# A change to a kernel

A Trainium2 kernel in raw Bass. Each change is traced through the code before it is run; then its result is given, and at the end why.

## The inputs

From the reference program:

~~~python
D_MODEL = 1024
BATCH = 1
SEQ = 512
DEPTH = 1
N_HEADS = 8
HEAD_DIM = 64
ATTN_WIDTH = N_HEADS * HEAD_DIM
KV_LATENT = 128
IDX_HEADS = 4
IDX_DIM = 32
TOPK_MAX = 256
Q_BLOCK = 128
ATTN_SCALE = HEAD_DIM ** -0.5
IDX_W_SCALE = (IDX_HEADS ** -0.5) * (IDX_DIM ** -0.5)
POOL_WINDOWS = (2, 4, 8, 16)
POOL_GROUPS = 4
POOL_GROUP_DIM = 128
POOL_WIDTH = POOL_GROUPS * POOL_GROUP_DIM
N_EXPERTS = 32
TOP_K = 4
D_FF = D_MODEL // 2
MOE_BLOCK = 512
SWIGLU_LIMIT = 7.0
SWIGLU_ALPHA = 1.702
RMS_EPS = 1e-6
COL_WIDTHS = (ATTN_WIDTH, KV_LATENT, IDX_HEADS * IDX_DIM, IDX_DIM, IDX_HEADS, POOL_WIDTH, D_MODEL, D_MODEL)
IN_WIDTH = sum(COL_WIDTHS)
SPLIT_OFFSETS = tuple(int(v) for v in np.cumsum(COL_WIDTHS)[:-1])
kernel_name = 'hybrid_dsa_pool_moe_adaln'
_drawn_inputs = setup_inputs
def setup_inputs(seed: int = 0) -> dict:
    key = jax.random.key(seed)
    ks = jax.random.split(key, 24)
    f32 = jnp.float32
    nrm = lambda k, shp, s: jax.random.normal(k, shp, f32) * s
    D = D_MODEL
    return {
        'x': nrm(ks[0], (BATCH, SEQ, D), 1.0),
        'c': nrm(ks[1], (BATCH, D), 1.0),
        'norm1_g': 1.0 + nrm(ks[2], (DEPTH, D), 0.05),
        'norm2_g': 1.0 + nrm(ks[3], (DEPTH, D), 0.05),
        'w_ada': nrm(ks[4], (DEPTH, D, 6 * D), 0.5 * D ** -0.5),
        'b_ada': nrm(ks[5], (DEPTH, 6 * D), 0.02),
        'w_in': nrm(ks[6], (DEPTH, D, IN_WIDTH), D ** -0.5),
        'kv_norm_g': 1.0 + nrm(ks[7], (DEPTH, KV_LATENT), 0.05),
        'w_uk': nrm(ks[8], (DEPTH, KV_LATENT, N_HEADS, HEAD_DIM), HEAD_DIM ** -0.5),
        'w_uv': nrm(ks[9], (DEPTH, KV_LATENT, N_HEADS, HEAD_DIM), KV_LATENT ** -0.5),
        'w_pool': nrm(ks[10], (DEPTH, POOL_GROUPS, POOL_GROUP_DIM, POOL_GROUP_DIM), POOL_GROUP_DIM ** -0.5),
        'pool_scale': 1.0 + nrm(ks[11], (DEPTH, POOL_WIDTH), 0.1),
        'w_a_up': nrm(ks[12], (DEPTH, ATTN_WIDTH, D), ATTN_WIDTH ** -0.5),
        'w_b_up': nrm(ks[13], (DEPTH, POOL_WIDTH, D), POOL_WIDTH ** -0.5),
        'w_out': nrm(ks[14], (DEPTH, D, D), D ** -0.5),
        'w_router': nrm(ks[15], (DEPTH, D, N_EXPERTS), D ** -0.5),
        'b_router': nrm(ks[16], (DEPTH, N_EXPERTS), 0.01),
        'w_gu': nrm(ks[17], (DEPTH, N_EXPERTS, D, 2 * D_FF), D ** -0.5),
        'b_gu': nrm(ks[18], (DEPTH, N_EXPERTS, 2 * D_FF), 0.02),
        'w_down': nrm(ks[19], (DEPTH, N_EXPERTS, D_FF, D), D_FF ** -0.5),
        'b_down': nrm(ks[20], (DEPTH, N_EXPERTS, D), 0.02),
        'final_g': 1.0 + nrm(ks[21], (D,), 0.05),
    }
def setup_inputs(seed=0):
    import zlib
    import numpy as np
    out = dict(_drawn_inputs(seed))
    spreads = {}
    factors = {'norm1_g': 2.991,
     'kv_norm_g': 4.879,
     'b_router': 11.006,
     'b_gu': 8.0,
     'b_down': 23.288,
     'norm2_g': 2.769}
    for name, (base, spread) in spreads.items():
        noise = np.random.default_rng([zlib.crc32(name.encode()), seed]).standard_normal(out[name].shape)
        drawn = base * np.exp(spread * noise) if base else spread * noise
        out[name] = __import__('jax').numpy.asarray(drawn.astype(out[name].dtype))
    for name, factor in factors.items():
        out[name] = (out[name] * factor).astype(out[name].dtype)
    return out
~~~

## The kernel

This version passes the check below. Parts that the changes do not touch are left out, as marked.

~~~python
# ... lines 1 to 3 stand in the diff
from concourse.alu_op_type import AluOpType as ALU
F32 = mybir.dt.float32
BF16 = mybir.dt.bfloat16
F32R = mybir.dt.float32r
U32 = mybir.dt.uint32
ACT = mybir.ActivationFunctionType
AX = mybir.AxisListType
P = 128
T, D = 512, 1024
C = T // P
KD = D // P
H, HD = 8, 64
# ... lines 16 to 22 left out
NE, TOPK, DFF = 32, 4, 512
KF = DFF // P
LIMIT, ALPHA, EPS = 7.0, 1.702, 1e-6
# ... lines 26 to 35 left out
HIDDEN = -1e30
NOWHERE = 4096.0
# ... lines 38 to 46 stand in the diff
    ctx = ExitStack()
    with ctx:
        def sb(name, shape, dt=F32):
            return ctx.enter_context(nc.sbuf_tensor(name, shape, dt))
        def sem(name):
            return ctx.enter_context(nc.semaphore(name))
        h2_dram = nc.dram_tensor("h2_rows", (T, HX), F32).ap()
# ... lines 54 to 56 left out
        mix = sb("mix", [P, 4096])
# ... lines 58 to 80 left out
        wr = sb("wr", [P, KD, NE])
# ... lines 82 to 84 left out
        nm1 = sb("nm1", [P, C])
        mask = sb("mask", [P, C, NE])
# ... lines 87 to 93 stand in the diff
        cmax = sb("cmax", [P, 1])
# ... lines 95 to 99 left out
        ps = ctx.enter_context(nc.psum_tensor("ps", [P, 8, CH], F32))
# ... lines 101 to 104 left out
        parts.enter_context(nc.sbuf_tensor("parts_gap", [P, 4096], F32))
        h_lo = parts.enter_context(nc.sbuf_tensor("h_lo", [P, KD, T], F32R))
        parts.close()
        X = sb("X", [P, C, D])
        ring3 = sb("ring3", [P, 4096])
        ring = [ring012[:, 0, :], ring012[:, 1, :], ring012[:, 2, :], ring3[:, :]]
        early = ExitStack()
        hT = early.enter_context(nc.sbuf_tensor("hT", [P, KD, T], F32))
        area_b = early.enter_context(nc.sbuf_tensor("area_b", [P, 4096], F32))
# ... lines 114 to 121 stand in the diff
        qT = area_b[:, 2048:4096].rearrange("p (g t) -> p g t", g=PG)
        dT = qT
        h2 = area_a[:, :].rearrange("p (c d) -> p c d", c=C)
# ... lines 125 to 132 left out
        A2b = attn[:, 1024:2048]
        sh2b = attn[:, 2048:3072]
# ... lines 135 to 150 left out
        ss3, rstd3, ss4, rstd4 = (col[:, 32 + 4 * i:36 + 4 * i] for i in range(4))
# ... lines 152 to 155 left out
        OHE = 4
# ... lines 157 to 160 left out
        braw = T3[0:3 * NE, 0:2, :].rearrange("p a t -> p (a t)")
        bres = uvp[0:3 * NE, :, :].rearrange("p a t -> p (a t)")
# ... lines 163 to 169 stand in the diff
        actT = attn[:, 1536:1536 + KF * slots].rearrange("p (k s) -> p k s", k=KF)
# ... lines 171 to 194 left out
        before = [None if n < FR else max(m for m in range(n) if slot_of[m] == slot_of[n])
                  for n in range(len(PIECES))]
# ... lines 197 to 239 left out
        for ch in range(C):
# ... lines 241 to 249 left out
        def bank(kind, i=0):
            return ps[:, number[kind, i] % 8, :]
        piece_in = [sem(f"piece_in{i}") for i in range(4)]
# ... lines 253 to 263 left out
        uk_in, uv_in, pool_in, wr_in, bg_in = (sem("uk_in"), sem("uv_in"), sem("pool_in"),
                                               sem("wr_in"), sem("bg_in"))
        brow_in, row_out, rows_in, g2_in = sem("brow_in"), sem("row_out"), sem("rows_in"), sem("g2_in")
        h2_out, wt_out, zero_out = sem("h2_out"), sem("wt_out"), sem("zero_out")
# ... lines 268 to 276 left out
        ss3_ok, h2_ok = sem("ss3_ok"), sem("h2_ok")
        nm_ok, ex_ok, wt_ok = sem("nm_ok"), sem("ex_ok"), sem("wt_ok")
        iug_ok, ius_ok, wc_ok = sem("iug_ok"), sem("ius_ok"), sem("wc_ok")
        pool_steps, dve_steps = sem("pool_steps"), sem("dve_steps")
        up_ok, prod_ok = sem("up_ok"), sem("prod_ok")
        mask_ok, oh_ok, oh_used, idx_ok = sem("mask_ok"), sem("oh_ok"), sem("oh_used"), sem("idx_ok")
        b3_ok = sem("b3_ok")
# ... lines 284 to 294 stand in the diff
        ov_tx, ov_xt, ov_gu, ov_gt, ov_th, ov_av = (sem("ov_" + n) for n in
                                                    ("tx", "xt", "gu", "gt", "th", "av"))
        ov_ta, ov_at, ov_dn, ov_y, ov_add = (sem("ov_" + n) for n in ("ta", "at", "dn", "y", "add"))
        ov_rk, ov_i1, ov_up, ov_wc = (sem("ov_" + n) for n in ("rk", "i1", "up", "wc"))
# ... lines 299 to 303 left out
        def rows(dram):
            return dram.rearrange("(c p) d -> p c d", p=P)
# ... lines 306 to 320 stand in the diff
        BLOCKS = [(kind, m) for kind, count in (("q", 4), ("pool", PG), ("gb", KD), ("ga", KD)) for m in range(count)]
        block_no = {kb: n for n, kb in enumerate(BLOCKS)}
# ... lines 323 to 344 left out
        def turned(b):
            return ps[:, b, :].rearrange("p (k s) -> p k s", k=4)[:, :, 0:slots]
        block = ctx.enter_context(nc.Block())
        @block.sync
        def _(sp):
# ... lines 350 to 354 left out
            def used(n):
                kind, i, _ = PIECES[n]
                if kind == "a":
                    sp.wait_ge(acc_ok, i + 1)
                elif kind in ("wb", "wa"):
                    sp.wait_ge(u_lo_ok, KD if kind == "wb" else 2 * KD)
                elif kind in ("q", "pool", "gb", "ga"):
                    sp.wait_ge(b_lo_ok, block_no[LAST_JOB[kind, i]] + 1)
                else:
                    sp.wait_ge(job_done, number[LAST_JOB[kind, i]] + 1)
            for n, (kind, i, src) in enumerate(PIECES):
                if n >= FR:
                    used(before[n])
                sp.dma_start(piece(kind, i), src).then_inc(piece_in[slot_of[n]], 16)
# ... lines 369 to 400 stand in the diff
                load_rest(i * 2, 0)
# ... lines 402 to 404 left out
            sp.wait_ge(job_done, number["rout", C - 1] + 1)
            sp.dma_start(bdn, b_down[0].rearrange("e (a n) -> e a n", a=2)).then_inc(bd_in, 16)
            sp.dma_start(fgb, spread(final_g)).then_inc(fg_in, 16)
            most = sp.value_load(cmaxi[0:1, 0:1], min_val=0, max_val=T)
            with sp.If(most > slots):
# ... lines 410 to 417 stand in the diff
            for ch in range(C):
                sp.wait_ge(res_ok, ch + 1)
                sp.dma_start(rows(out[0])[:, ch, :], res[:, ch, :]).then_inc(out_done, 16)
            sp.wait_ge(out_done, 16 * C)
        @block.gpsimd
        def _(pool):
            chain = [0]
            def link(ins):
                chain[0] += 1
                ins.then_inc(pool_chain, 1)
                pool.wait_ge(pool_chain, chain[0])
# ... lines 429 to 465 left out
            for h in range(H):
                at = HD * (h % 2)
# ... lines 468 to 480 left out
            for g, w in enumerate(WINDOWS):
# ... lines 482 to 486 left out
                while span < w:
                    dst = win[:, n % 2, :]
# ... lines 489 to 494 left out
                nc.gpsimd.tensor_tensor(dT[:, g, :], dT[:, g, :], apad[:, g, PAD:PAD + T],
                                        ALU.subtract).then_inc(d_ok, 1)
# ... lines 497 to 504 left out
            pool.wait_ge(job_done, number["V", C - 1] + 1)
# ... lines 506 to 511 stand in the diff
            link(nc.gpsimd.tensor_copy(b3[2 * NE:3 * NE, :], bres[2 * NE:3 * NE, :]))
            link(nc.gpsimd.tensor_tensor(braw[2 * NE:3 * NE, :], bres[2 * NE:3 * NE, :],
                                         b3[2 * NE:3 * NE, :], ALU.subtract))
            nc.gpsimd.tensor_copy(b3[2 * NE:3 * NE, :], braw[2 * NE:3 * NE, :]).then_inc(b3_ok, 1)
# ... lines 516 to 521 left out
            pool.wait_ge(by_vec, emptied[number["row", 11]])
# ... lines 523 to 527 left out
            pool.dma_start(sh2b, spread(ada_dram[1])).then_inc(rows_in, 16)
            pool.dma_start(A2b, spread(ada_dram[2])).then_inc(rows_in, 16)
# ... lines 530 to 532 left out
            for ch in range(C):
                pool.wait_ge(h2_ok, ch + 1)
                pool.dma_start(rows(h2_dram)[:, ch, 0:D], h2[:, ch, :]).then_inc(h2_out, 16)
# ... lines 536 to 542 stand in the diff
                                        in_offset=bass.IndirectOffsetOnAxis(ap=iug[0:slots, b:b + 1], axis=0),
                                        bounds_check=last_row, oob_is_err=False).then_inc(done, 16)
            def scatter(b, which, done):
                pool.indirect_dma_start(out=y_dram, in_=Y[0:slots, b, :], in_offset=None,
                                        out_offset=bass.IndirectOffsetOnAxis(ap=which, axis=0),
                                        bounds_check=last_row, oob_is_err=False,
                                        compute_op=ALU.add).then_inc(done, 16)
            pool.wait_ge(h2_out, 16 * C)
            pool.wait_ge(wt_out, 16)
# ... lines 552 to 602 left out
        def _(act):
            chain = [0]
            def link(ins):
                chain[0] += 1
                ins.then_inc(act_chain, 1)
                act.wait_ge(act_chain, chain[0])
# ... lines 609 to 619 left out
            for ch in range(C):
                nc.scalar.activation(xn[:, ch, :], X[:, ch, :], ACT.Copy,
                                     scale=rstd[:, ch:ch + 1]).then_inc(xn_ok, 1)
# ... lines 623 to 688 left out
            for g in range(NGR):
# ... lines 690 to 709 left out
                if g == 0:
                    for i in range(PG):
                        nc.scalar.activation(zT[:, i, :], job("z", i), ACT.Copy,
                                             scale=svT[:, 24 + i:25 + i]).then_inc(by_act, 1)
# ... lines 714 to 725 left out
            for m in range(KD):
                src = job("ga", m)
                if m >= 2:
                    act.wait_ge(by_vec, emptied[number["A", m - 2]])
# ... lines 730 to 743 stand in the diff
                buffer_free(act, ("merged", k))
                nc.scalar.activation(merged_part(k, 0), mT[:, k, :], ACT.Copy)
                nc.scalar.activation(w_out_part(k, 0), piece("wo", 0)[:, k, :], ACT.Copy).then_inc(o_hi_ok, 1)
            def h2T_copy(ch):
                for half in range(2):
                    nc.scalar.activation(h2T[:, 4 * half:4 * half + 4, ch * P:(ch + 1) * P],
                                         job("h2T", 2 * ch + half).rearrange("p (k t) -> p k t", k=4),
                                         ACT.Copy).then_inc(by_act, 1)
            def logits(ch):
                act.wait_ge(wr_in, 32)
# ... lines 754 to 768 left out
            for ch in range(C):
# ... lines 770 to 776 stand in the diff
            def rows_high(e):
# ... lines 778 to 817 stand in the diff
                    with act.Fori(0, NE) as e:
# ... lines 819 to 826 stand in the diff
            act.wait_ge(ss_ok, 1)
# ... lines 828 to 834 left out
        def _(dve):
            chain = [0]
            def link(ins):
                chain[0] += 1
                ins.then_inc(dve_chain, 1)
                dve.wait_ge(dve_chain, chain[0])
# ... lines 841 to 931 left out
            def ada_rows(j):
                r, half = (j - 4) // 2, (j - 4) % 2
                row = small[32 * r:32 * r + 1, 1536 * half:1536 * half + CH]
                v.tensor_tensor(row, job("row", j)[32 * r:32 * r + 1, :], row, ALU.add).then_inc(by_vec, 1)
# ... lines 936 to 955 left out
            def up_low(kind, m):
                dve.wait_ge(u_hi_ok, (KD if kind == "A" else 0) + m + 1)
                at = buffer_of((kind, m))
# ... lines 959 to 1010 left out
            for m in range(KD):
# ... lines 1012 to 1021 left out
                v.tensor_tensor(mT[:, m, :], mT[:, m, :], t, ALU.add).then_inc(by_vec, 1)
                if m < KD - 2:
                    up_low("A", m + 1)
            for k in range(1, KD):
# ... lines 1026 to 1043 stand in the diff
                t = relu[:, ch % 2, :]
                link(v.scalar_tensor_tensor(out=t, in0=b_, scalar=0.5, in1=g1b[:, sl], op0=ALU.mult,
                                            op1=ALU.mult))
                v.tensor_tensor(X[:, ch, sl], X[:, ch, sl], t, ALU.add).then_inc(by_vec, 1)
# ... lines 1048 to 1061 left out
            v.tensor_scalar(nm1[:, :], m8[:, :, 0], -1.0, None, ALU.mult).then_inc(nm_ok, 1)
# ... lines 1063 to 1069 left out
            def token_softmax():
                dve.wait_ge(ex_ok, C)
                link(v.tensor_tensor(wts[:, :, :], ex[:, :, :], mask[:, :, :], ALU.mult))
                link(v.reduce_sum(sm[:, 0, :], wts[:, :, :], axis=AX.X))
# ... lines 1074 to 1081 stand in the diff
                                        scalar=1.0, in1=mask[:, :, :], op0=ALU.add, op1=ALU.mult))
            v.tensor_copy(cmaxi[:, :], cmax[:, :])
            v.tensor_scalar(rankm[:, :, :], rankm[:, :, :], -1.0, None, ALU.add).then_inc(by_vec, 1)
            dve.wait_ge(by_vec, emptied[number["rank", 0]])
            def rows_low(e):
                dve.wait_ge(xh_ok, e + 1)
                for half in range(2):
# ... lines 1089 to 1097 stand in the diff
                link(v.tensor_scalar(ixa[:, 1, lo:lo + n], b_[:, :, 0], float(P), None, ALU.mult))
                link(v.tensor_tensor(ixa[:, 1, lo:lo + n], b_[:, :, 1], ixa[:, 1, lo:lo + n], ALU.add))
                return v.tensor_tensor(idx[:, lo:lo + n], ixa[:, 0, lo:lo + n], ixa[:, 1, lo:lo + n], ALU.add)
            for g in range(NE // OHE):
# ... lines 1102 to 1110 left out
                if g == 1:
# ... lines 1112 to 1124 stand in the diff
                dve.wait_ge(dn_done, e + 1)
                dve.wait_ge(wc_ok, e + 1)
                if reused:
                    dve.wait_ge(y_added, e * 16 - 16)
                for half in range(2):
                    sl = slice(half * CH, (half + 1) * CH)
                    last = v.scalar_tensor_tensor(out=Y[0:slots, b, sl], in0=ps[0:slots, 2 + half, :],
# ... lines 1132 to 1170 stand in the diff
                with dve.Fori(0, OVER) as r:
                    v.tensor_scalar(rankm[:, :, :], rankm[:, :, :], -float(slots), None, ALU.add).then_inc(ov_rk, 1)
                    dve.wait_ge(ov_rk, r + 1)
                    dve.sem_inc(dve_steps, 1)
                    with dve.Fori(0, NE) as e:
# ... lines 1176 to 1184 left out
                        v.tensor_scalar(ixa[:, 1, 0:1], b_[:, 0:1], float(P), None, ALU.mult).then_inc(ov_i1, 1)
                        dve.wait_ge(ov_i1, n * 2 + 1)
# ... lines 1187 to 1203 stand in the diff
                            sl = slice(half * CH, (half + 1) * CH)
                            last = v.scalar_tensor_tensor(out=Y[0:slots, 0, sl], in0=ps[0:slots, 2 + half, :],
# ... lines 1206 to 1230 left out
        def _(pe):
            mm = nc.tensor.matmul
# ... lines 1233 to 1252 left out
            for i in range(8):
# ... lines 1254 to 1256 left out
                for k in range(4):
                    at = (4 * half + k) * P
# ... lines 1259 to 1361 left out
            def branch(kind, m):
# ... lines 1363 to 1365 left out
                at = buffer_of((kind, m))
# ... lines 1367 to 1378 left out
            def h2_turn(ch):
                pe.wait_ge(h2_ok, ch + 1)
                for half in range(2):
                    b_ = start("h2T", 2 * ch + half)
                    for k in range(4):
                        at = (4 * half + k) * P
# ... lines 1385 to 1427 left out
            def turn_rows(b, done):
# ... lines 1429 to 1431 left out
                last.then_inc(done, 1)
            def biases(e, half):
# ... lines 1434 to 1453 stand in the diff
                for e in range(g * OHE, (g + 1) * OHE):
                    b_ = bank("ix", min(g, 1))
                    at = 3 * (e if g == 0 else e - OHE)
# ... lines 1457 to 1465 left out
            pe.wait_ge(xg_in[0], 16)
# ... lines 1467 to 1476 stand in the diff
                for k in range(KF):
                    last = nc.tensor.transpose(ps[:, 6, k * P:k * P + slots], av[:, k * P:(k + 1) * P],
                                               ident[0:slots, 0:slots])
                last.then_inc(done, 1)
            def down(w, done):
                for half in range(2):
                    for k in range(KF):
# ... lines 1484 to 1504 stand in the diff
            expert(1, 1, 0)
# ... lines 1506 to 1509 left out
            pe.wait_ge(wt_ok, 1)
            for ch in range(C):
# ... lines 1512 to 1521 stand in the diff
                    with pe.Fori(0, NE) as e:
# ... lines 1523 to 1527 left out
                        pe.wait_ge(ov_xg, n * 16 + 16)
# ... lines 1529 to 1536 stand in the diff
                        down(down_w[0], ov_dn)
# ... lines 1538 to 1564 left out
~~~

## The check

Each version is built for the chip and then run in the instruction-level simulator with its race detector on. The run must end, and the outputs must be finite and agree with the reference within bounds. A version can fail by a data race, a semaphore race, a deadlock, NaN or inf, wrong values, a read of memory that it has not written, or a refusal by the build. The simulator fills memory that was never written with NaN and refuses most reads of bytes that still belong to an earlier tile.

## Change 1, to the kernel above

~~~diff
--- before.py
+++ after.py
@@ -1,3 +1,4 @@
+import math
 from contextlib import ExitStack
 import concourse.bass as bass
 from concourse import mybir
@@ -38,9 +39,11 @@
 SLOTS = 96
 HX = D + NE
 CH = 512
-GK = 2
-GP = KD // GK
+HK = KD // 2
+KFR = 2
 NG = 4
+SEQ = KD + KFR
+SIG_MAX = 1.0 / (1.0 + math.exp(-ALPHA * LIMIT))
 def trunk(nc, x, c, norm1_g, norm2_g, w_ada, b_ada, w_in, kv_norm_g, w_uk, w_uv, w_pool, pool_scale,
           w_a_up, w_b_up, w_out, w_router, b_router, w_gu, b_gu, w_down, b_down, final_g, out,
           slots=SLOTS):
@@ -87,7 +90,6 @@
         maskh = sb("maskh", [P, C, NE], BF16)
         sm = sb("sm", [P, 2, C])
         wts = sb("wts", [P, C, NE])
-        wth = sb("wth", [P, C, NE])
         rankm = sb("rankm", [P, C, NE])
         ixa = sb("ixa", [P, 2, NE])
         idx = sb("idx", [P, NE], U32)
@@ -114,8 +116,9 @@
         area_a = early.enter_context(nc.sbuf_tensor("area_a", [P, 4096], F32))
         early.close()
         late = sb("late", [P, 4, T])
-        xhl = sb("xhl", [P, 2, KD, P], F32R)[:, :, :, 0:slots]
-        whl = sb("whl", [P, NG, 2, GK, CH], F32R)
+        xhl = sb("xhl", [P, 2, KD, slots], F32R)
+        ahl = sb("ahl", [P, 2, KFR, slots], F32R)
+        whl = sb("whl", [P, NG, 2, D], F32R)
         q_latT = hT
         xn = area_a[:, :].rearrange("p (c d) -> p c d", c=C)
         zT = area_b[:, 0:2048].rearrange("p (g t) -> p g t", g=PG)
@@ -163,7 +166,6 @@
         XG = apad[:, :, :].rearrange("p g t -> p (g t)").rearrange("p (b d) -> p b d", b=2)
         xgT = mix[:, 0:KD * slots].rearrange("p (k s) -> p k s", k=KD)
         Y = mix[:, 1024:3072].rearrange("p (b d) -> p b d", b=2)
-        gt = mix[0:slots, 3072:3584]
         up1 = mix[0:slots, 3584:4096]
         th = attn[0:slots, 512:1024]
         av = attn[0:slots, 1024:1536]
@@ -284,11 +286,12 @@
         act_chain, dve_chain, pool_chain = sem("act_chain"), sem("dve_chain"), sem("pool_chain")
         xg_in = [sem("xg_in0"), sem("xg_in1")]
         tx_done = sem("tx_done")
-        gt_ok, th_ok, av_ok = sem("gt_ok"), sem("th_ok"), sem("av_ok")
+        th_ok, av_ok = sem("th_ok"), sem("av_ok")
         hi_ok, lo_ok = sem("hi_ok"), sem("lo_ok")
         granule_used = sem("granule_used")
         xh_ok, xl_ok = sem("xh_ok"), sem("xl_ok")
         ta_done, actT_ok, dn_done, y_ok = sem("ta_done"), sem("actT_ok"), sem("dn_done"), sem("y_ok")
+        ah_ok, al_ok = sem("ah_ok"), sem("al_ok")
         y_added = sem("y_added")
         ov_go, ov_w, ov_oh, ov_ix, ov_idx, ov_xg = (sem("ov_" + n) for n in
                                                     ("go", "w", "oh", "ix", "idx", "xg"))
@@ -306,15 +309,27 @@
         def spread(row, n=D):
             return row.rearrange("(o n) -> o n", o=1).broadcast_to([P, n])
         def expert_pieces(e):
-            gu = w_gu[0, bass.ds(e, 1), :, :].rearrange("a (k p) n -> p (a k) n", p=P)
-            dn = w_down[0, bass.ds(e, 1), :, :].rearrange("a (k p) n -> p (a k) n", p=P)
-            return gu[:, :, 0:DFF], gu[:, :, DFF:2 * DFF], dn
+            gu = w_gu[0, bass.ds(e, 1), :, :].rearrange("a (p k) n -> p (a k n)", k=KD)
+            dn = w_down[0, bass.ds(e, 1), :, :].rearrange("a (p k) n -> p (a k n)", k=KF)
+            return gu[:, 0:HK * D], gu[:, HK * D:KD * D], dn
         SG, SU, SD = FR - 1, slot_of[NFP - 3], (slot_of[NFP - 2], slot_of[NFP - 1])
-        gate_w, up_w = (ring[s].rearrange("p (k n) -> p k n", k=KD) for s in (SG, SU))
+        gu_w = [ring[s].rearrange("p (k n) -> p k n", k=HK) for s in (SG, SU)]
         down_w = [ring[s].rearrange("p (k n) -> p k n", k=KF) for s in SD]
         front_of = [slot_of.count(s) for s in range(FR)]
         def came(eng, slot, n):
             eng.wait_ge(piece_in[slot], n * 16 + 16 * (front_of[slot] + 1))
+        def up_at(e, i):
+            return i if isinstance(e, int) and e == 0 else e * SEQ - KFR + i
+        def down_at(e, i):
+            if isinstance(e, int) and e == NE - 1:
+                return NE * SEQ - KFR + i
+            return e * SEQ + SEQ - KFR + KD + i
+        def up_buffer(e, parity, i):
+            return up_at(e if isinstance(e, int) else 2 + parity, i) % NG
+        def down_buffer(e, parity, i):
+            return down_at(e if isinstance(e, int) else 2 + parity, i) % NG
+        def gu_part(i):
+            return gu_w[i // HK][:, i % HK, :]
         def front_came(eng, kind, i=0):
             n = place[kind, i]
             eng.wait_ge(piece_in[slot_of[n]], 16 * (slot_of[:n + 1].count(slot_of[n])))
@@ -369,32 +384,32 @@
                 if n == 3:
                     sp.dma_start(kvgb[:, :], spread(kv_norm_g[0], LAT)).then_inc(kvg_in, 16)
                 if n == 5:
-                    sp.dma_start(wr[:, :, :], w_router[0].rearrange("(k p) n -> p k n", p=P)).then_inc(wr_in, 16)
+                    sp.dma_start(wr[:, :, :], w_router[0].rearrange("(p k) n -> p k n", k=KD)).then_inc(wr_in, 16)
                     sp.dma_start(br[:, :], b_router[0].rearrange("(e o) -> e o", o=1)).then_inc(wr_in, 16)
             sp.wait_ge(job_done, number["ga", KD - 1] + 1)
             for ch in range(C):
                 sp.dma_start(X[:, ch, :], rows(x[0])[:, ch, :]).then_inc(x_back[ch], 16)
             srcs = expert_pieces(0)
-            for j, slot, dst in ((1, SU, up_w), (0, SG, gate_w), (2, SD[0], down_w[0])):
+            for j, slot, dst in ((1, SU, ring[SU]), (0, SG, ring[SG]), (2, SD[0], ring[SD[0]])):
                 if j:
                     used(NFP - 4 + j)
                 else:
                     sp.wait_ge(job_done, number["out", 2 * C - 2] + 1)
                 sp.dma_start(dst, srcs[j]).then_inc(piece_in[slot], 16)
             def load_gate(e):
-                sp.wait_ge(lo_ok, e * 2 * GP - GP)
-                sp.dma_start(gate_w, expert_pieces(e)[0]).then_inc(piece_in[SG], 16)
+                sp.wait_ge(lo_ok, up_at(e - 1, HK))
+                sp.dma_start(ring[SG], expert_pieces(e)[0]).then_inc(piece_in[SG], 16)
             def load_rest(e, b, first=False, last=False):
                 if first:
                     used(NFP - 1)
-                    sp.dma_start(down_w[b], expert_pieces(e)[2]).then_inc(piece_in[SD[b]], 16)
-                sp.wait_ge(lo_ok, e * 2 * GP)
-                sp.dma_start(up_w, expert_pieces(e)[1]).then_inc(piece_in[SU], 16)
+                    sp.dma_start(ring[SD[b]], expert_pieces(e)[2]).then_inc(piece_in[SD[b]], 16)
+                sp.wait_ge(lo_ok, up_at(e - 1, KD))
+                sp.dma_start(ring[SU], expert_pieces(e)[1]).then_inc(piece_in[SU], 16)
                 if not last:
                     load_gate(e + 1)
                 if not first:
                     sp.wait_ge(dn_done, e - 1)
-                    sp.dma_start(down_w[b], expert_pieces(e)[2]).then_inc(piece_in[SD[b]], 16)
+                    sp.dma_start(ring[SD[b]], expert_pieces(e)[2]).then_inc(piece_in[SD[b]], 16)
             load_gate(1)
             load_rest(1, 1, first=True)
             with sp.Fori(1, NE // 2 - 1) as i:
@@ -410,8 +425,8 @@
                 with sp.Fori(0, OVER) as r:
                     with sp.Fori(0, NE) as e:
                         sp.wait_ge(ov_go, r * NE + e + 1)
-                        for d_, s_ in zip((gate_w, up_w, down_w[0]), expert_pieces(e)):
-                            sp.dma_start(d_, s_).then_inc(ov_w, 16)
+                        for slot, s_ in zip((SG, SU, SD[0]), expert_pieces(e)):
+                            sp.dma_start(ring[slot], s_).then_inc(ov_w, 16)
             sp.wait_ge(moe_done, 1)
             for ch in range(C):
                 sp.dma_start(Yin[:, ch, :], rows(y_dram)[:, ch, :]).then_inc(y_in[ch], 16)
@@ -506,6 +521,7 @@
             for part in range(3):
                 pool.dma_start(braw[part * NE:(part + 1) * NE, :], b_gu[0]).then_inc(bg_in, 16)
             pool.wait_ge(bg_in, 48)
+            link(nc.gpsimd.tensor_scalar(braw[:, DFF:2 * DFF], braw[:, DFF:2 * DFF], 1.0, 0.0, ALU.add, ALU.add))
             link(nc.gpsimd.tensor_copy(b3, braw))
             link(nc.gpsimd.tensor_tensor(bres, braw, b3, ALU.subtract))
             nc.gpsimd.tensor_copy(b3[NE:2 * NE, :], bres[NE:2 * NE, :])
@@ -536,7 +552,7 @@
             pool.wait_ge(ss3_ok, C)
             pool.dma_start(g2b, spread(ada_dram[3])).then_inc(g2_in, 16)
             pool.wait_ge(wt_ok, 1)
-            pool.dma_start(rows(h2_dram)[:, :, D:HX], wth[:, :, :]).then_inc(wt_out, 16)
+            pool.dma_start(rows(h2_dram)[:, :, D:HX], wts[:, :, :]).then_inc(wt_out, 16)
             last_row = pool.to_reg(T - 1)
             def gather(b, done):
                 pool.indirect_dma_start(out=XG[0:slots, b, :], out_offset=None, in_=h2_dram,
@@ -730,14 +746,19 @@
                 nc.scalar.activation(relu[:, m % 2, :], src, ACT.Tanh, scale=0.5).then_inc(by_act, 1)
                 up_high("A", m)
                 block_high(block_no["ga", m] + 2)
-            def weights_high(e, up, first=False):
-                came(act, SU if up else SG, e)
-                w = up_w if up else gate_w
-                for j in range(GP):
-                    if not first:
-                        act.wait_ge(granule_used, e * 2 * GP + (up * GP + j - NG + 1))
-                    nc.scalar.activation(whl[:, j % NG, 0, :, :], w[:, j * GK:(j + 1) * GK, :],
-                                         ACT.Copy).then_inc(hi_ok, 1)
+            def hi_part(n, buf, part):
+                if not isinstance(n, int) or n >= NG:
+                    act.wait_ge(granule_used, n - NG + 1)
+                nc.scalar.activation(whl[:, buf, 0, :], part, ACT.Copy).then_inc(hi_ok, 1)
+            def up_high_parts(e, parity, lo, hi):
+                for i in range(lo, hi):
+                    if i % HK == 0:
+                        came(act, SU if i else SG, e)
+                    hi_part(up_at(e, i), up_buffer(e, parity, i), gu_part(i))
+            def down_high_parts(e, parity, half_e):
+                came(act, SD[parity], half_e)
+                for i in range(KFR):
+                    hi_part(down_at(e, i), down_buffer(e, parity, i), down_w[parity][:, i, :])
             for k in range(KD):
                 front_came(act, "wo", 0)
                 act.wait_ge(by_vec, emptied[number["A", k]])
@@ -770,7 +791,7 @@
                 nc.scalar.activation(ex[:, ch, :], lg[:, ch, 0:NE], ACT.Exp, bias=nm1[:, ch:ch + 1]).then_inc(ex_ok, 1)
             act.wait_ge(h2_out, 16 * C)
             act.wait_ge(zero_out, 16 * 8)
-            weights_high(0, 0, first=True)
+            up_high_parts(0, 0, 0, HK)
             def xgT_copy(ok):
                 nc.scalar.activation(xgT[:, 0:4, :], turned(4), ACT.Copy)
                 nc.scalar.activation(xgT[:, 4:8, :], turned(5), ACT.Copy).then_inc(ok, 1)
@@ -778,40 +799,46 @@
                 act.wait_ge(tx_done, e + 1)
                 nc.scalar.activation(xhl[:, 0, 0:4, :], turned(4), ACT.Copy)
                 nc.scalar.activation(xhl[:, 0, 4:8, :], turned(5), ACT.Copy).then_inc(xh_ok, 1)
-            def tanh_gate(e):
-                act.wait_ge(gt_ok, e + 1)
-                nc.scalar.activation(th, gt, ACT.Tanh, scale=0.5 * ALPHA).then_inc(th_ok, 1)
+            def gate_sigmoid(e):
+                act.wait_ge(granule_used, up_at(e, KD))
+                nc.scalar.activation(th, ps[0:slots, 0, :], ACT.Sigmoid, scale=ALPHA).then_inc(th_ok, 1)
             def token_weights(e, b):
                 nc.scalar.activation(WC[0:slots, b:b + 1], XG[0:slots, b, bass.ds(e + D, 1)], ACT.Copy).then_inc(wc_ok, 1)
             def actT_copy(e):
                 act.wait_ge(ta_done, e + 1)
-                nc.scalar.activation(actT[:, :, :], turned(6), ACT.Copy).then_inc(actT_ok, 1)
-            def expert(e, b, last=False):
-                weights_high(e, 1)
-                tanh_gate(e)
+                nc.scalar.activation(actT[:, KFR:KF, :], turned(6)[:, KFR:KF, :], ACT.Copy).then_inc(actT_ok, 1)
+                nc.scalar.activation(ahl[:, 0, :, :], turned(6)[:, 0:KFR, :], ACT.Copy).then_inc(ah_ok, 1)
+            def expert(e, b, half_e, last=False):
+                up_high_parts(e, b, HK, KD)
+                down_high_parts(e - 1, 1 - b, half_e + b - 1)
                 if not last:
-                    weights_high(e + 1, 0)
+                    up_high_parts(e + 1, 1 - b, 0, 2)
+                gate_sigmoid(e)
+                if not last:
                     rows_high(e + 1)
+                    up_high_parts(e + 1, 1 - b, 2, HK)
                 actT_copy(e)
                 if not last:
                     act.wait_ge(y_ok, e)
                     token_weights(e + 1, 1 - b)
             rows_high(0)
             token_weights(0, 0)
-            weights_high(0, 1)
-            tanh_gate(0)
-            weights_high(1, 0)
+            up_high_parts(0, 0, HK, KD)
+            up_high_parts(1, 1, 0, 2)
+            gate_sigmoid(0)
             rows_high(1)
             token_weights(1, 1)
+            up_high_parts(1, 1, 2, HK)
             actT_copy(0)
-            expert(1, 1)
-            expert(2, 0)
+            expert(1, 1, 0)
+            expert(2, 0, 1)
             with act.Fori(1, NE // 2 - 1) as i:
-                expert(i * 2 + 1, 1)
-                expert(i * 2 + 2, 0)
+                expert(i * 2 + 1, 1, i)
+                expert(i * 2 + 2, 0, i + 1)
             act.wait_ge(wtT_done, 1)
             nc.scalar.activation(wtT, ps[0:NE, 7, :], ACT.Copy).then_inc(wtT_ok, 1)
-            expert(NE - 1, 1, last=True)
+            expert(NE - 1, 1, NE // 2 - 1, last=True)
+            down_high_parts(NE - 1, 1, NE // 2 - 1)
             most = act.value_load(cmaxi[0:1, 0:1], min_val=0, max_val=T)
             with act.If(most > slots):
                 with act.Fori(0, OVER) as r:
@@ -819,8 +846,8 @@
                         n = r * NE + e
                         act.wait_ge(ov_tx, n + 1)
                         xgT_copy(ov_xt)
-                        act.wait_ge(ov_gt, n + 1)
-                        nc.scalar.activation(th, gt, ACT.Tanh, scale=0.5 * ALPHA).then_inc(ov_th, 1)
+                        act.wait_ge(ov_gu, n * 2 + 1)
+                        nc.scalar.activation(th, ps[0:slots, 0, :], ACT.Sigmoid, scale=ALPHA).then_inc(ov_th, 1)
                         act.wait_ge(ov_ta, n + 1)
                         nc.scalar.activation(actT[:, :, :], turned(6), ACT.Copy).then_inc(ov_at, 1)
                         nc.scalar.activation(WC[0:slots, 0:1], XG[0:slots, 0, bass.ds(e + D, 1)], ACT.Copy).then_inc(ov_wc, 1)
@@ -1026,18 +1053,24 @@
                 merged_low(k)
             dve.wait_ge(rows_in, 64)
             link(v.scalar_tensor_tensor(out=A2b, in0=A2b, scalar=1.0, in1=n2b, op0=ALU.add, op1=ALU.mult))
-            def weights_low(e, up, granules=range(GP)):
-                w = up_w if up else gate_w
-                for j in granules:
-                    dve.wait_ge(hi_ok, e * 2 * GP + (up * GP + j + 1))
-                    v.tensor_tensor(whl[:, j % NG, 1, :, :], w[:, j * GK:(j + 1) * GK, :], whl[:, j % NG, 0, :, :],
-                                    ALU.subtract).then_inc(lo_ok, 1)
+            def lo_part(n, buf, part):
+                dve.wait_ge(hi_ok, n + 1)
+                v.tensor_tensor(whl[:, buf, 1, :], part, whl[:, buf, 0, :], ALU.subtract).then_inc(lo_ok, 1)
+            def up_low_parts(e, parity, lo, hi):
+                for i in range(lo, hi):
+                    lo_part(up_at(e, i), up_buffer(e, parity, i), gu_part(i))
+            def down_low_parts(e, parity):
+                for i in range(KFR):
+                    lo_part(down_at(e, i), down_buffer(e, parity, i), down_w[parity][:, i, :])
+            def by_k(row):
+                return row.rearrange("p (q k) -> p k q", k=KD)
             def h2_rows(ch):
                 dve.wait_ge(ss3_ok, ch + 1)
                 link(v.reciprocal(rstd3[:, ch:ch + 1], ss3[:, ch:ch + 1]))
-                link(v.scalar_tensor_tensor(out=h2[:, ch, :], in0=X[:, ch, :], scalar=rstd3[:, ch:ch + 1],
-                                            in1=A2b, op0=ALU.mult, op1=ALU.mult))
-                v.tensor_tensor(h2[:, ch, :], h2[:, ch, :], sh2b, ALU.add).then_inc(h2_ok, 1)
+                rows_ = h2[:, ch, :].rearrange("p (k q) -> p k q", k=KD)
+                link(v.scalar_tensor_tensor(out=rows_, in0=by_k(X[:, ch, :]), scalar=rstd3[:, ch:ch + 1],
+                                            in1=by_k(A2b), op0=ALU.mult, op1=ALU.mult))
+                v.tensor_tensor(rows_, rows_, by_k(sh2b), ALU.add).then_inc(h2_ok, 1)
             def x1_half(ch, half):
                 b_ = job("out", 2 * ch + half)
                 sl = slice(half * CH, (half + 1) * CH)
@@ -1074,8 +1107,7 @@
                 link(v.reciprocal(sm[:, 1, :], sm[:, 0, :]))
                 for ch in range(C):
                     last = v.tensor_scalar(wts[:, ch, :], wts[:, ch, :], sm[:, 1, ch:ch + 1], None, ALU.mult)
-                link(last)
-                v.tensor_scalar(wth[:, :, :], wts[:, :, :], 0.5, None, ALU.mult).then_inc(wt_ok, 1)
+                last.then_inc(wt_ok, 1)
             b_ = job("rank")
             v.tensor_reduce(cmax[:, :], b_[:, C * NE:(C + 1) * NE], op=ALU.max, axis=AX.X)
             link(v.scalar_tensor_tensor(out=rankm[:, :, :], in0=b_[:, 0:C * NE].rearrange("p (c e) -> p c e", c=C),
@@ -1089,9 +1121,21 @@
                     ks = slice(4 * half, 4 * half + 4)
                     last = v.tensor_tensor(xhl[:, 1, ks, :], turned(4 + half), xhl[:, 0, ks, :], ALU.subtract)
                 last.then_inc(xl_ok, 1)
-            def gate_limit(e):
-                dve.wait_ge(granule_used, e * 2 * GP + GP)
-                v.tensor_scalar(gt, ps[0:slots, 0, :], LIMIT, None, ALU.min).then_inc(gt_ok, 1)
+            def act_low(e):
+                dve.wait_ge(ah_ok, e + 1)
+                v.tensor_tensor(ahl[:, 1, :, :], turned(6)[:, 0:KFR, :], ahl[:, 0, :, :], ALU.subtract).then_inc(al_ok, 1)
+            def by_f(row):
+                return row.rearrange("s (q k) -> s k q", k=KF)
+            def activate(up_done, th_done, gate, prod, done, n):
+                dve.wait_ge(*up_done)
+                v.tensor_scalar(up1, ps[0:slots, 1, :], LIMIT + 1.0, 1.0 - LIMIT, ALU.min, ALU.max).then_inc(gate, 1)
+                dve.wait_ge(gate, n)
+                dve.wait_ge(*th_done)
+                v.scalar_tensor_tensor(out=up1, in0=th, scalar=SIG_MAX, in1=up1, op0=ALU.min,
+                                       op1=ALU.mult).then_inc(prod, 1)
+                dve.wait_ge(prod, n)
+                v.scalar_tensor_tensor(out=av.rearrange("s (k q) -> s k q", k=KF), in0=by_f(ps[0:slots, 0, :]),
+                                       scalar=LIMIT, in1=by_f(up1), op0=ALU.min, op1=ALU.mult).then_inc(done, 1)
             def token_rows(b_, lo, n):
                 b_ = b_[:, 0:3 * n].rearrange("p (e a) -> p e a", a=3)
                 v.tensor_scalar(ixa[:, 0, lo:lo + n], b_[:, :, 2], -NOWHERE, NOWHERE, ALU.mult, ALU.add)
@@ -1112,13 +1156,11 @@
                     dve.wait_ge(oh_used, 1)
                     token_rows(bank("ix", 0), 0, OHE).then_inc(idx_ok, 1)
                 if g == 2:
-                    weights_low(0, 0)
+                    up_low_parts(0, 0, 0, HK)
                 if g == 3:
                     rows_low(0)
                 if g == 5:
-                    weights_low(0, 1)
-                    gate_limit(0)
-            weights_low(1, 0, range(1))
+                    up_low_parts(0, 0, HK, KD)
             dve.wait_ge(oh_used, NE // OHE)
             token_rows(bank("ix", 1), OHE, NE - OHE).then_inc(idx_ok, 1)
             def weighted(e, b, reused=True):
@@ -1132,39 +1174,32 @@
                                                   scalar=WC[0:slots, b:b + 1], in1=g2b[0:slots, sl],
                                                   op0=ALU.mult, op1=ALU.mult)
                 last.then_inc(y_ok, 1)
-            def expert(e, first=False, last=False):
-                if not first:
-                    weights_low(e, 1)
-                    gate_limit(e)
-                    if not last:
-                        weights_low(e + 1, 0)
-                dve.wait_ge(granule_used, e * 2 * GP + 2 * GP)
-                v.tensor_scalar(up1, ps[0:slots, 1, :], LIMIT, -LIMIT, ALU.min, ALU.max).then_inc(up_ok, 1)
-                dve.wait_ge(up_ok, e + 1)
-                v.scalar_tensor_tensor(out=up1, in0=up1, scalar=1.0, in1=gt, op0=ALU.add,
-                                       op1=ALU.mult).then_inc(prod_ok, 1)
-                if not last and not first:
+            def gated(e):
+                activate((granule_used, up_at(e, KD)), (th_ok, e + 1), up_ok, prod_ok, av_ok, e + 1)
+            def expert(e, b, reused=True, last=False):
+                up_low_parts(e, b, HK, KD)
+                down_low_parts(e - 1, 1 - b)
+                if not last:
+                    up_low_parts(e + 1, 1 - b, 0, 2)
+                gated(e)
+                if not last:
                     rows_low(e + 1)
-                dve.wait_ge(prod_ok, e + 1)
-                dve.wait_ge(th_ok, e + 1)
-                v.scalar_tensor_tensor(out=av, in0=th, scalar=1.0, in1=up1, op0=ALU.add,
-                                       op1=ALU.mult).then_inc(av_ok, 1)
-                if first:
-                    rows_low(e + 1)
-                    weights_low(e + 1, 0, range(1, GP))
+                    up_low_parts(e + 1, 1 - b, 2, HK)
+                weighted(e - 1, 1 - b, reused)
+                act_low(e)
             dve.wait_ge(g2_in, 16)
-            expert(0, first=True)
-            expert(1)
-            weighted(0, 0, reused=False)
-            expert(2)
-            weighted(1, 1, reused=False)
+            up_low_parts(1, 1, 0, 2)
+            gated(0)
+            rows_low(1)
+            up_low_parts(1, 1, 2, HK)
+            act_low(0)
+            expert(1, 1, reused=False)
+            expert(2, 0, reused=False)
             with dve.Fori(1, NE // 2 - 1) as i:
-                expert(i * 2 + 1)
-                weighted(i * 2, 0)
-                expert(i * 2 + 2)
-                weighted(i * 2 + 1, 1)
-            expert(NE - 1, last=True)
-            weighted(NE - 2, 0)
+                expert(i * 2 + 1, 1)
+                expert(i * 2 + 2, 0)
+            expert(NE - 1, 1, last=True)
+            down_low_parts(NE - 1, 1)
             weighted(NE - 1, 1)
             most = dve.value_load(cmaxi[0:1, 0:1], min_val=0, max_val=T)
             with dve.If(most > slots):
@@ -1187,17 +1222,7 @@
                         v.tensor_tensor(ixa[:, 1, 0:1], b_[:, 1:2], ixa[:, 1, 0:1], ALU.add).then_inc(ov_i1, 1)
                         dve.wait_ge(ov_i1, n * 2 + 2)
                         v.tensor_tensor(iug[:, 0:1], ixa[:, 0, 0:1], ixa[:, 1, 0:1], ALU.add).then_inc(ov_idx, 1)
-                        dve.wait_ge(ov_gu, n * 2 + 1)
-                        v.tensor_scalar(gt, ps[0:slots, 0, :], LIMIT, None, ALU.min).then_inc(ov_gt, 1)
-                        dve.wait_ge(ov_gu, n * 2 + 2)
-                        v.tensor_scalar(up1, ps[0:slots, 1, :], LIMIT, -LIMIT, ALU.min, ALU.max).then_inc(ov_up, 1)
-                        dve.wait_ge(ov_up, n * 2 + 1)
-                        v.scalar_tensor_tensor(out=up1, in0=up1, scalar=1.0, in1=gt, op0=ALU.add,
-                                               op1=ALU.mult).then_inc(ov_up, 1)
-                        dve.wait_ge(ov_up, n * 2 + 2)
-                        dve.wait_ge(ov_th, n + 1)
-                        v.scalar_tensor_tensor(out=av, in0=th, scalar=1.0, in1=up1, op0=ALU.add,
-                                               op1=ALU.mult).then_inc(ov_av, 1)
+                        activate((ov_gu, n * 2 + 2), (ov_th, n + 1), ov_up, ov_gt, ov_av, n + 1)
                         dve.wait_ge(ov_wc, n + 1)
                         dve.wait_ge(ov_dn, n + 1)
                         for half in range(2):
@@ -1434,20 +1459,24 @@
                 pe.wait_ge(b3_ok, 1)
                 mm(ps[0:slots, half, :], sel3[:, bass.ds(e, 1)].broadcast_to([3 * NE, slots]), b3[:, half * CH:(half + 1) * CH],
                    start=True, stop=False)
-            def up_half(e, half, w, done):
-                biases(e, half)
-                for k in range(KD):
-                    last = mm(ps[0:slots, half, :], xgT[:, k, :], w[:, k, :], start=False, stop=(k == KD - 1))
-                last.then_inc(done, 1)
-            def up_half_parts(e, half):
-                biases(e, half)
-                for j in range(GP):
-                    pe.wait_ge(lo_ok, e * 2 * GP + (half * GP + j + 1))
-                    for q in range(GK):
-                        k = j * GK + q
-                        for a, b in ((0, 0), (0, 1), (1, 0)):
-                            last = mm(ps[0:slots, half, :], xhl[:, a, k, :], whl[:, j % NG, b, q, :], start=False,
-                                      stop=(k == KD - 1 and a == 1))
+            def up_whole(e, done):
+                for half in range(2):
+                    biases(e, half)
+                    for k in range(KD):
+                        last = mm(ps[0:slots, half, :], xgT[:, k, :], gu_part(k)[:, half * CH:(half + 1) * CH], start=False,
+                                  stop=(k == KD - 1))
+                    last.then_inc(done, 1)
+            def up_parts(e, parity, lo, hi):
+                if lo == 0:
+                    for half in range(2):
+                        biases(e, half)
+                for k in range(lo, hi):
+                    pe.wait_ge(lo_ok, up_at(e, k) + 1)
+                    at = up_buffer(e, parity, k)
+                    for a, b in ((0, 0), (0, 1), (1, 0)):
+                        for half in range(2):
+                            last = mm(ps[0:slots, half, :], xhl[:, a, k, :], whl[:, at, b, half * CH:(half + 1) * CH],
+                                      start=False, stop=(k == KD - 1 and a == 1))
                     last.then_inc(granule_used, 1)
             def places(g):
                 pe.wait_ge(oh_ok, g + 1)
@@ -1467,10 +1496,10 @@
             turn_rows(0, tx_done)
             places(3)
             pe.wait_ge(xl_ok, 1)
-            up_half_parts(0, 0)
+            up_parts(0, 0, 0, HK)
             places(4)
             places(5)
-            up_half_parts(0, 1)
+            up_parts(0, 0, HK, KD)
             places(6)
             places(7)
             def turn_act(done):
@@ -1484,21 +1513,34 @@
                         last = mm(ps[0:slots, 2 + half, :], actT[:, k, :], w[:, k, half * CH:(half + 1) * CH],
                                   start=(k == 0), stop=(k == KF - 1))
                 last.then_inc(done, 1)
+            def down_parts(e, parity, half_e):
+                pe.wait_ge(actT_ok, e + 1)
+                pe.wait_ge(al_ok, e + 1)
+                for i in range(KFR):
+                    pe.wait_ge(lo_ok, down_at(e, i) + 1)
+                    at = down_buffer(e, parity, i)
+                    for a, b in ((0, 0), (0, 1), (1, 0)):
+                        for half in range(2):
+                            last = mm(ps[0:slots, 2 + half, :], ahl[:, a, i, :], whl[:, at, b, half * CH:(half + 1) * CH],
+                                      start=(i == 0 and a + b == 0), stop=False)
+                    last.then_inc(granule_used, 1)
+                came(pe, SD[parity], half_e)
+                for k in range(KFR, KF):
+                    for half in range(2):
+                        last = mm(ps[0:slots, 2 + half, :], actT[:, k, :], down_w[parity][:, k, half * CH:(half + 1) * CH],
+                                  start=False, stop=(k == KF - 1))
+                last.then_inc(dn_done, 1)
             def expert(e, b, half_e, first=False, last=False):
                 if not first:
                     pe.wait_ge(xl_ok, e + 1)
-                    for half in range(2):
-                        up_half_parts(e, half)
+                    up_parts(e, b, 0, KD)
                 if not last:
                     pe.wait_ge(xg_in[1 - b], (half_e + b) * 16 + 16)
                     turn_rows(1 - b, tx_done)
                 if not first:
-                    pb = 1 - b
-                    came(pe, SD[pb], half_e + b - 1)
-                    pe.wait_ge(actT_ok, e)
                     if not isinstance(e, int) or e > 1:
                         pe.wait_ge(y_ok, e - 1)
-                    down(down_w[pb], dn_done)
+                    down_parts(e - 1, 1 - b, half_e + b - 1)
                 pe.wait_ge(av_ok, e + 1)
                 turn_act(ta_done)
             expert(0, 0, 0, first=True)
@@ -1512,10 +1554,8 @@
                 last = nc.tensor.transpose(ps[0:NE, 7, ch * P:(ch + 1) * P], wts[:, ch, :], ident[:, :])
             last.then_inc(wtT_done, 1)
             expert(NE - 1, 1, NE // 2 - 1, last=True)
-            pe.wait_ge(actT_ok, NE)
             pe.wait_ge(y_ok, NE - 1)
-            came(pe, SD[1], NE // 2 - 1)
-            down(down_w[1], dn_done)
+            down_parts(NE - 1, 1, NE // 2 - 1)
             most = pe.value_load(cmaxi[0:1, 0:1], min_val=0, max_val=T)
             with pe.If(most > slots):
                 with pe.Fori(0, OVER) as r:
@@ -1529,8 +1569,7 @@
                         turn_rows(0, ov_tx)
                         pe.wait_ge(ov_xt, n + 1)
                         pe.wait_ge(ov_w, n * 48 + 48)
-                        for half, w in enumerate((gate_w, up_w)):
-                            up_half(e, half, w, ov_gu)
+                        up_whole(e, ov_gu)
                         pe.wait_ge(ov_av, n + 1)
                         turn_act(ov_ta)
                         pe.wait_ge(ov_at, n + 1)
~~~

### Trace

Step 1. The diff in order.
- Constants: SEQ = 10 granules per expert, KFR = 2, HK = 4, SIG_MAX.
- `wth` and `gt` go. `xhl` shrinks, `ahl` is new, `whl` becomes [P, 4, 2, 1024].
- Semaphores: `gt_ok` out; `ah_ok`, `al_ok` in.
- Weights load as rows `(p k)`; the index helpers `up_at`, `down_at` and the buffers are new.
- SP: the `wr` layout and the `lo_ok` thresholds.
- Pool: +1 on the up bias; the DMA reads `wts`.
- ACT: granule copies, Sigmoid, `ahl` high part.
- DVE: low parts, permuted `h2`, `activate`, `act_low`.
- PE: `up_parts` on banks 0 and 1 together, `down_parts` on 2 and 3.
- Overflow: `up_whole`, `activate`.

Step 2. Granule numbers. up(0) = 0..7, up(1) = 8..15, down(0) = 16,17, up(2) = 18..25, down(1) = 26,27. At the end up(31) = 308..315, down(30) = 316,317, and the special case gives down(31) = 318,319. Nothing is skipped or doubled. ACT's `expert(1)` issues 12..15, 16,17, 18,19, 20,21 after a prologue ending at 11. DVE issues the same order, and PE consumes in that order.

Step 3. Do register experts pick the right buffer? Even e: 10e-2 mod 4 = 2, and up_at(2,0) = 18 gives 2. Odd e: 28 mod 4 = 0, as 8 for expert 1. Down even 36 gives 0, odd 46 gives 2; down(31) = 318 gives 2. In the last loop trip, i = 14, `e + 1` = 31 takes 308 by formula. All agree.

Step 4. Reuse of `whl`: `act.wait_ge(granule_used, n - NG + 1)` for n = 8 needs 5, so granule 4 is consumed. DVE waits `hi_ok` n+1, PE waits `lo_ok` n+1. Each of the three semaphores has one incrementing engine.

Step 5. Can the startup stall? Granules 4..7 need `granule_used` 1..4, which `up_parts(0, 0, 0, HK)` supplies before `places(4)`. It needs `xl_ok` 1 from g == 3, before the g == 5 low parts. Granules 8..11 need 5..8, from the second half. ACT's sigmoid(0) waits 8; `rows_high(1)` waits `tx_done` 2, which PE gives before `av_ok`. No cycle.

Step 6. Middle trip, e = 2. ACT's 20,21 in `expert(1)` need counts 17,18, given by `down_parts(0)`. That waits `actT_ok` 1, `al_ok` 1 and `lo_ok` 18, all from earlier work. DVE's `weighted(0)` waits `dn_done` 1, then `act_low(1)` waits `ah_ok` 2, which follows `ta_done` 2, which follows `av_ok` 2 from `gated(1)`, earlier on DVE. In expert 2, `down_parts(1)` waits `y_ok` 1, set by `weighted(0)`. The last trip: granule 318 needs 315, reached in `up_parts(31)`. It all advances.

Step 7. Weight slots. `load_gate(1)` waits `lo_ok` 4; `load_rest(2)` waits up_at(1, 8) = 16, exactly up(1) complete. SD is reloaded after `dn_done` e-1, so expert e-2 has finished. ACT's `down_high_parts(e - 1, 1 - b, half_e + b - 1)` passes half 0 for experts 0 and 1, and 15 for 30 and 31, matching each load count. This holds.

Step 8. PSUM banks 0 and 1. PE overwrites them for e+1 only after `av_ok` e+1, which comes after the last DVE read and, through `th_ok`, the ACT read. DVE reads bank 1 while ACT reads bank 0: different banks. Does bank 1, now biased before `places(4)`, hit an older reader? PE has passed `xg_in[0]` and `xl_ok` 1. The gather follows `wt_out` and the softmax, and DVE read `rank` before rows_low. `ix` 1 cannot be bank 1, since the old code overwrote bank 1 between `places(5)` and `places(6)`. Closed as far as printed lines go; the job table is left out.

Step 9. Bank 6 and `ahl`. ACT reads bank 6 twice, then `ah_ok` admits DVE. The next `turn_act` follows `down_parts`, which waited `al_ok`. `ahl` and `actT` are rewritten after `ta_done`, issued after the matmuls that read them; the Trainium skill's TensorE page says matmuls complete in program order. Banks 2 and 3 wait `y_ok`. `start` is true only for (i, a, b) = (0, 0, 0), once in each bank, and the PSUM page's clearing is per bank, so neither half clears the other.

Step 10. Values. Partition p, chunk k holds model row 8p + k in `w_gu` and `wr`; `h2` is stored at k*128 + q from column 8q + k, and every transpose takes 128-column chunks. `w_down` has row 4p + k, and `av` at k*128 + q takes column 4q + k. Consistent. `A2b` and `sh2b` are permuted with X.

Step 11. Activation. up+1 comes from the bias and is clamped to [-6, 8]. min(sigmoid(αg), SIG_MAX) equals sigmoid(α·min(g, 7)) since sigmoid rises. The product with min(g, 7) is unhalved, so full `wts` replace `wth`. `braw[:, DFF:2 * DFF]` is the up half, 512 of 1024 columns, changed before the split and linked. `up1`, `th` and `av` are ordered by `gate`, `th_ok` and `prod`.

Step 12. Legality. Each DVE instruction has at most one PSUM tensor input. Pool's new operation is SBUF only. Strided PSUM reads are four-byte. Merging `(a k n)` joins a size-1 `a` whose stride (1048576) does not chain with k's 8192; with one element that stride is never stepped. The builder's handling is not printed, so it stays a small doubt.

Step 13. Space: `late` 8192, `xhl` 6144, `ahl` 1536, `whl` 32768: 48640 bytes against the early 49152. `whl` now starts 512 bytes inside `hT`'s end; `xhl` lay there before. ACT first writes after `h2_out` and `zero_out`, long after the projections that read hT; the other uses of hT are left out. `area_a`'s h2 is guarded by `h2_out`.

Step 14. Overflow: `ov_up` and `ov_gt` each rise once per n, matching the n + 1 waits; `ov_gu` rises twice. `up_whole` reads both rings after `ov_w`.

Step 15. No fault was found. The riskiest new access is DVE reading bank 6 in `act_low` against the next `turn_act`; `pe.wait_ge(al_ok, e + 1)` closes it. The remaining risk is the size-1 merge and unseen aliases. The forecast is a pass.

Verdict before the run: it passes the check (chance of passing: 80 in 100).

### Result

The version passed the check. It also gave the right result on a Trainium2 chip.

## Why change 1 passed

A near version failed with a data race:

~~~text
PsumBankConflict: PSUM bank conflict (core 0): DVE READ(ps) and the earlier Activation READ(ps) both use PSUM bank 6, partitions 0-31, and nothing orders them: the earlier instruction is Activation instruction #272 and engine DVE is only synchronized with Activation instructions through #271.
Prior Instruction I-1222 : ACT Activation out=[dt.float32@attn_set+1728:[[5184, 128], [1, 192]]] in=[dt.float32@ps_set+3328:[[4096, 128], [128, 2], [1, 96]], 0, 1, 0] func=ActivationFunctionType.Copy  update:S[actT_ok]++1
[cut]
~~~

From that version to this one (the hunks that bear on the fault; 4 others are left out):

~~~diff
--- before.py
+++ after.py
@@ -805,6 +807,6 @@
             def actT_copy(e):
                 act.wait_ge(ta_done, e + 1)
+                nc.scalar.activation(actT[:, KFR:KF, :], turned(6)[:, KFR:KF, :], ACT.Copy).then_inc(actT_ok, 1)
                 nc.scalar.activation(ahl[:, 0, :, :], turned(6)[:, 0:KFR, :], ACT.Copy).then_inc(ah_ok, 1)
-                nc.scalar.activation(actT[:, KFR:KF, :], turned(6)[:, KFR:KF, :], ACT.Copy).then_inc(actT_ok, 1)
             def expert(e, b, half_e, last=False):
                 up_high_parts(e, b, HK, KD)
~~~

The place most easily broken is PSUM bank 6. `actT_copy` reads it twice on ACT, then DVE reads it in `act_low`, whose only wait on ACT here is `dve.wait_ge(ah_ok, e + 1)`.

In this version the `ahl` copy that raises `ah_ok` comes second, after the `actT` copy. ACT is strict FIFO, and DVE's wait on the last copy covers both reads.

The near version swapped the two lines, so `ah_ok` rose after the first copy. The message names the second, ACT #272. Its input starts at 3328 = 6 × 512 + 256, the chunks `KFR:KF`, and it updates `actT_ok`. DVE was synchronized only through #271, likely the `ahl` copy. The DVE side is likely the `act_low` subtraction; the message prints only its read of bank 6.

The deciding rule is in the PSUM skill page and agrees with the message: two engines may not use one bank and quadrant at once, reads against reads included. Different columns do not help.

The next write to bank 6 is also closed. `down_parts` waits `actT_ok` and `al_ok` at e + 1 before the following `turn_act`.

The trace in hindsight. The forecast was right. Step 9 decided it: "ACT reads bank 6 twice, then `ah_ok` admits DVE" is exactly the order the near version lacked. Step 15 ranked the DVE read against the next `turn_act` as riskiest; the ACT read before it was the closer edge, and step 9 had closed it. Recounted, granules 0 to 319, the buffers 2, 0, 0, 2 and 48640 against 49152 bytes hold. Step 8 rested on the left-out job table, step 13 on left-out uses of `hT`, and step 12 left the merge of `(a k n)` open. The pass settles that the build takes that merge and that the checker finds no conflict there.

To carry over. When one PSUM bank and quadrant is read by several instructions on one engine and then by another engine, check that the second engine's wait covers the last of those reads (here through a semaphore raised by that read), even when all accesses are reads of different columns.
